# A change to a kernel

A Trainium2 kernel in raw Bass. Each change is traced through the code before it is run; then its result is given, and at the end why.

## The inputs

From the reference program:

~~~python
D_MODEL = 1024
BATCH = 1
SEQ = 256
DEPTH = 2
HEAD_DIM = 64
N_HEADS_A = 8
N_HEADS_B = 8
N_KV_B = 2
GQA_GROUP = N_HEADS_B // N_KV_B
DILATED_BRANCHES = ((128, 1), (512, 4), (2048, 16))
SWA_WINDOW = 128
BLK = 128
ROPE_THETA = 10000.0
D_FF = 3584
N_EXPERTS = 8
TOP_K = 2
RMS_EPS = 1e-5
WIDTH_A = N_HEADS_A * HEAD_DIM
WIDTH_B = N_HEADS_B * HEAD_DIM
KV_WIDTH_B = N_KV_B * HEAD_DIM
MIX_WIDTH = WIDTH_A + WIDTH_B
IN_SIZES = (WIDTH_A, WIDTH_A, WIDTH_A, WIDTH_B, KV_WIDTH_B, KV_WIDTH_B)
IN_WIDTH = sum(IN_SIZES)
IN_SPLITS = tuple(int(c) for c in np.cumsum(IN_SIZES)[:-1])
N_DENSE = (DEPTH + 1) // 2
N_MOE = DEPTH // 2
DEPTH_2 = 1
CTX_LEN = 256
GRID_W = 64
N_HEADS = 8
D_ATTN = N_HEADS * 2 * HEAD_DIM
D_HYENA = D_MODEL
SHORT_CONV = 3
FILTER_EMB = 33
FILTER_ORDER = 64
DECAY_TARGET = 1e-2
FAST_DECAY_PCT = 0.3
SLOW_DECAY_PCT = 1.5
D_FF_2 = 2816
Q_BLOCK = 128
N_MOD = 9
N_PROJ = 3 * D_HYENA + 3 * D_ATTN + 2 * D_MODEL
EPS = 1e-6
_drawn_inputs = setup_inputs
def setup_inputs(seed=0):
    out = dict(first_inputs(seed))
    for name, value in second_inputs(seed + 1).items():
        if name != "x":
            out[name + "_2"] = value
    return out
def setup_inputs(seed=0):
    import zlib
    import numpy as np
    out = dict(_drawn_inputs(seed))
    spreads = {}
    factors = {'mix_norm_a': 3.757,
     'mix_norm_b': 3.913,
     'sinks': 4.783,
     'ffn_norm': 3.191,
     'final_norm': 2.795,
     'b_ada_2': 3.733,
     'norm_g_2': 4.8,
     'hy_conv_b_2': 36.881,
     'filt_b1_2': 4.479,
     'filt_b2_2': 4.377,
     'filt_b3_2': 3.135,
     'filt_freq_2': 8.0,
     'lambda_k1_2': 24.632,
     'subln_g_2': 64.0,
     'lambda_q2_2': 3.835,
     'lambda_k2_2': 6.613}
    for name, (base, spread) in spreads.items():
        noise = np.random.default_rng([zlib.crc32(name.encode()), seed]).standard_normal(out[name].shape)
        drawn = base * np.exp(spread * noise) if base else spread * noise
        out[name] = jnp.asarray(drawn.astype(out[name].dtype))
    for name, factor in factors.items():
        out[name] = (out[name] * factor).astype(out[name].dtype)
    return out
~~~

## The kernel

This version passes the check below. Parts that the changes do not touch are left out, as marked.

~~~python
import math
from contextlib import ExitStack
import numpy as np
import concourse.bass as bass
from concourse import mybir
F32 = mybir.dt.float32
F32R = mybir.dt.float32r
I32 = mybir.dt.int32
U32 = mybir.dt.uint32
ALU = mybir.AluOpType
ACT = mybir.ActivationFunctionType
X = mybir.AxisListType.X
P = 128
# ... lines 14 to 38 left out
def shape_constants():
    L = SEQ
    parts = {}
    parts["ident"] = np.eye(P)
# ... lines 43 to 76 left out
    ph = freq * (t[:P, None] + 0.5)
# ... lines 78 to 103 left out
def build(nc, t, out, AT1, N1, AT2, N2):
    ctx = ExitStack()
    with ctx:
# ... lines 107 to 159 left out
        with nc.sbuf_tensor("arena", [P, AR_N], F32) as arena:
# ... lines 161 to 172 left out
        def ar(off, *shape):
            n = int(np.prod(shape))
            assert off + n <= AR_N, (off, n)
            v = arena[:, off:off + n]
            if len(shape) == 1:
                return v
            if len(shape) == 2:
                return v.rearrange("p (a b) -> p a b", a=shape[0])
            return v.rearrange("p (a b c) -> p a b c", a=shape[0], b=shape[1])
        vec_row = arow[:, :, :].rearrange("p w n -> p (w n)")
        qkT = ar(0, 14, SEQ)
        S = [ar(3584, 4, 384), ar(5120, 4, 384)]
        PT = ar(6656, 4, 384)
        qkv = ar(13072, TILES, QKV)
        kdup = ar(17680, TILES, 2 * P)
# ... lines 188 to 199 left out
        xgT = ar(0, KC, P)
        ye = ar(1024, D)
        sel = ar(2048, TILES, P)
        returned = hT[:, :, :].rearrange("p k n -> p (k n)"), ar(0, TILES * D)
        chosen = ar(2816, TILES, NE)
        xrow = xn[:, 0, :]
        blank = ar(18192, 256)
        sgW, hhW = (hT[:, k:k + 4, :].rearrange("p k n -> p (k n)").rearrange("p (t n) -> p t n", t=TILES) for k in (0, 4))
        KF = ar(0, 4, D)
        folds = [ar(4096, 4, SEQ), xn[:, 1, :].rearrange("p (c n) -> p c n", c=4)]
        c2 = ar(5120, N2)
        H0 = 5120 + N2
        hs, hd, ha = ar(H0, TILES, D), ar(H0 + 2048, TILES, D), ar(H0 + 4096, TILES, D)
        flt = ar(H0 + 6144, 1024)
        decay = ar(H0 + 6144 + 1024, D)
        H0 -= D
        x0T, uT = ar(H0, KC, SEQ), ar(H0 + 2048, KC, SEQ)
        utok = ar(H0 + 4096, TILES, D)
        Y = ar(H0 + 6144, 4, D)
        assert H0 + 6144 + 4096 <= AR_N
        YH = ar(0, TILES, D)
        V2 = ar(2048, 4, D)
        qT2 = ar(6144 + 256, KC, SEQ)
        kT2 = ar(8192 + 256, KC, 2 * SEQ)
        kraw = ar(12288 + 256, 4, D)
        qraw = ar(4096, TILES, D)
        E2 = ar(12288 + 256, 2, 2, 512)
        PT2 = ar(12288 + 256 + 2048, 2, 512)
        O2 = ar(16384 + 256, TILES, D)
        SGh, SGd = xn[:, :, :], ar(4096, TILES, D)
        split_u = [arenaR[:, o:o + 2048].rearrange("p (k n) -> p k n", k=KC) for o in (H0, H0 + 2048)]
        split_h = [hcTR, hTR]
        split_c = [xnR[:, :, :].rearrange("p t n -> p (t n)").rearrange("p (k n) -> p k n", k=KC), hcTR]
        split_x = [xs[:, 1, :, :], hTR]
        x_tok = ar(0, TILES, D)
        Kc, Vc = gateG[:, 0:2, :], cs
        YD = ar(2048, TILES, D)
        def late_dst(nm, tt, n):
            v, c = (YH, n) if nm == "hyo" else (qraw, n) if nm == "q2" else (kraw, n) if n < 2 else (V2, n - 2)
# ... lines 239 to 243 left out
        def qk_dst(i):
            c = 2 * (i % 4)
            return kT2[:, c:c + 2, SEQ:2 * SEQ] if i < 4 else qT2[:, c:c + 2, :] if i < 8 else kT2[:, c:c + 2, 0:SEQ]
        ps = ctx.enter_context(nc.psum_tensor("ps", [P, 8, 512], F32))
# ... lines 248 to 253 left out
        ident = k1("ident")
# ... lines 255 to 269 left out
        pj_act, pj_dve = sem("pj_act"), sem("pj_dve")
# ... lines 271 to 276 left out
        rope_ready, qt_tp, qt_act, qt_dve = (sem(n) for n in ("rope_ready", "qt_tp", "qt_act", "qt_dve"))
# ... lines 278 to 295 left out
        a, b, s, f, ja, jd, q, xc = 0, 0, 0, 0, 0, 0, 0, 0
        ph = {}
        A_LANDED, TILES_THROUGH, landed, through = [], [], [[0, 0], [0, 0]], 0
# ... lines 299 to 307 left out
        def proj(name, nb, tiles=2, by="both", split=False):
            nonlocal ja, jd, q
            ph[name] = dict(a=a, nb=nb, ja=ja, jd=jd, td=through, tiles=tiles, by=by, q=q, name=name)
            q += nb if split else 0
            take(nb, 1, tiles)
            ja += {"both": nb * tiles // 2, "act": nb * tiles}.get(by, 0)
            jd += {"both": nb * tiles // 2, "dve": nb * tiles}.get(by, 0)
# ... lines 315 to 347 left out
        proj("hyo", 2, split=True)
        proj("gt2", 4, by="act", split=True)
        proj("dao", 2, by="dve", split=True)
        proj("wo", 2, by="post", split=True)
        TILES_THROUGH[ph["wo"]["a"]] += 1
        ffn("ff1", NB2)
        NORMS = ["ff0c", "mixc", "mixx"]
        LATE = [(nm, n) for nm, nb in (("z", 6), ("q2", 2), ("kv2", 4), ("hyo", 2), ("gt2", 4), ("dao", 2), ("wo", 2)) for n in range(nb)]
# ... lines 356 to 361 stand in the diff
        call = {n: i for i, n in enumerate(NORMS)}
        XR = {n: i + 1 for i, n in enumerate(["out0", "dense", "out1", "moe", "final", "ff0c", "ff0x"])}
        SQ = {n: i + 1 for i, n in enumerate(["ff0c", "final", "ff0c_out", "mixc", "ff0x_out", "mixx"])}
        PN, at = {}, dict(std=0, xn=0, tp=0, hi=0, lo=0)
        for nm in ("attn0", "mix0", "ffn0", "attn1", "mix1", "ffn1", "ff0x", "ff1"):
# ... lines 367 to 421 left out
        def emptied(p, i, u, tt):
            T = p["tiles"]
            if p["by"] == "both":
                return (pj_act, i * T + (T // 2 * u + tt // 2 + 1 + p["ja"])) if tt % 2 == 0 else (pj_dve, i * T + (T // 2 * u + tt // 2 + 1 + p["jd"]))
            if p["by"] == "act":
                return pj_act, i * (2 * T) + (T * u + tt + 1 + p["ja"])
            return pj_dve, i * (2 * T) + (T * u + tt + 1 + p["jd"])
# ... lines 429 to 438 left out
        def _(sp):
# ... lines 440 to 463 left out
                def A(n, i, u):
                    a0 = p["a"] + u
                    for h in range(2):
                        if isinstance(i, int) and i == 0 and a0 - 2 not in SPLIT:
                            half_free(a0, h)
                        else:
                            sp.wait_ge(A_split, e * (2 * nb) + i * 4 + (2 * (p["q"] + u) - 3 + h))
                        sl = slice(4 * h, 4 * h + 4)
                        sp.dma_start(ringA[:, a0 % 2, sl, 0:FB], w2d(wg)[:, sl, bass.ds(n * FB, FB)]).then_inc(A_full[a0 % 2][h], 16)
                        sp.dma_start(ringA[:, a0 % 2, sl, FB:BW], w2d(wu)[:, sl, bass.ds(n * FB, FB)]).then_inc(A_full[a0 % 2][h], 16)
# ... lines 474 to 504 left out
                def A(e, i, u):
                    a0 = p["a"] + u
                    for h in range(2):
                        if isinstance(e, int) and e == 0 and isinstance(i, int) and i == 0:
                            half_free(a0, h)
                        else:
                            sp.wait_ge(A_split, e * (2 * nb) + i * 4 + (2 * (p["q"] + u) - 3 + h))
                        sl = slice(4 * h, 4 * h + 4)
                        sp.dma_start(ringA[:, a0 % 2, sl, :], w2d((wg, wu)[u](e))[:, sl, bass.ds(i * BW, BW)]).then_inc(A_full[a0 % 2][h], 16)
# ... lines 514 to 614 left out
            load_proj(ph["hyo"], t["w_hy_out_2"])
            load_proj(ph["gt2"], t["w_in_2"], 6 * D)
# ... lines 617 to 627 left out
        def _(pe):
            mm = nc.tensor.matmul
            tr = nc.tensor.transpose
            LOW_ROWS_LAST, LOW_WEIGHTS_LAST = ((0, 0), (0, 1), (1, 0)), ((0, 0), (1, 0), (0, 1))
            def idle_products(n):
                for _ in range(n):
                    mm(ps[:, 0, :], ident, c1[:, 0:BW], start=True, stop=True)
            def norm(c):
                for k in range(KC):
# ... lines 637 to 641 left out
                    if k == 2 and c == call["mixx"]:
                        pe.wait_ge(pj_act, ph["kvc"]["ja"] + 2)
                    for tt in range(TILES):
                        last = tr(ps[:, norm_bank(k), tt * P:(tt + 1) * P], xn[:, tt, k * P:(k + 1) * P], ident)
# ... lines 646 to 649 left out
            def turn_rows(nm, tt, hf):
                p = PN[nm]
                pe.wait_ge(pn_xn, p["xn"] + (2 * hf + tt if p["mixed"] else tt) + 1)
                for j in range(4):
                    last = tr(ps[:, rows_bank(nm, tt, hf), j * P:(j + 1) * P], tokens(nm)[:, tt, (4 * hf + j) * P:(4 * hf + j + 1) * P], ident)
# ... lines 655 to 659 left out
            def project_split(p, nm, after):
                nb, T = p["nb"], p["tiles"]
                if p["ja"]:
                    pe.wait_ge(pj_act, p["ja"])
                    pe.wait_ge(pj_dve, p["jd"])
# ... lines 665 to 688 left out
            def project(p, lhs, bank=lambda u, tt: 4 + 2 * u + tt, last_cols=BW, between=None):
                nb, T = p["nb"], p["tiles"]
                if p["ja"]:
                    pe.wait_ge(pj_act, p["ja"])
                    pe.wait_ge(pj_dve, p["jd"])
# ... lines 694 to 964 left out
            def heads(l):
# ... lines 966 to 970 left out
                def turn_heads(c):
                    pe.wait_ge(rope_ready, 3 * l + (1 if c < 8 else 2 if c < 12 else 3))
                    before = c // 2 - 1 if c < 8 else 3 if c < 10 else c // 2
                    if c >= 4:
                        pe.wait_ge(qt_act if c % 2 == 0 else qt_dve, 7 * l + before)
# ... lines 976 to 978 left out
                    last.then_inc(qt_tp, 1)
                def scores(g):
                    gi = 4 * l + g
                    if gi:
                        pe.wait_ge(nm_ready, gi)
                    for j in range(4):
                        cq, ck, o, _ = head(4 * g + j)
                        mm(ps[:, 4 + j, 0:P], qkT[o:o + HD, cq, 0:P], qkT[o:o + HD, ck, 0:P], start=True, stop=True)
                        last = mm(ps[:, 4 + j, P:384], qkT[o:o + HD, cq, P:SEQ], qkT[o:o + HD, ck, :], start=True, stop=True)
                    last.then_inc(sc_done, 1)
                def turn_weights(g, js):
                    gi = 4 * l + g
                    pe.wait_ge(e_ready, gi + 1)
                    for j in js:
                        if 4 * gi + j >= 2:
                            pe.wait_ge(pt_act if j % 2 == 0 else pt_dve, 2 * gi + j // 2)
                        for q in range(3):
                            last = tr(ps[:, 2 + j % 2, q * P:(q + 1) * P], S[g % 2][:, j, q * P:(q + 1) * P], ident)
# ... lines 997 to 1017 left out
                pe.wait_ge(qt_act, 7 * l + 4)
                pe.wait_ge(qt_dve, 7 * l + 4)
                scores(0)
# ... lines 1021 to 1025 left out
                scores(1)
                spreads(0)
                mods(1)
                pe.wait_ge(qt_act, 7 * (l + 1))
                pe.wait_ge(qt_dve, 7 * (l + 1))
                for g in range(4):
# ... lines 1032 to 1043 left out
                    if g < 2:
                        scores(g + 2)
# ... lines 1046 to 1056 left out
            for g in range(3):
                r = VROWS[g]
                last = tr(ps[:, 7, g * P:g * P + r], vst[0:r, g, :], ident[0:r, 0:r])
            last.then_inc(vt_done, 1)
            for l in range(2):
# ... lines 1062 to 1073 left out
                for _ in range(0 if l else 16):
                    tr(ps[:, 6, 0:P], ident, ident)
# ... lines 1076 to 1126 left out
            def context_tile(q):
                p, tt = ph["kvc"], q % 2
                a0 = p["a"] + q // 2
                if q >= 2:
                    pe.wait_ge(pj_act, p["ja"] + q - 1)
# ... lines 1132 to 1153 left out
            pe.wait_ge(pj_act, ph["kvc"]["ja"])
# ... lines 1155 to 1204 left out
            def turn_u(half):
                for tt in range(TILES):
                    for c in range(4):
                        last = tr(ps[:, 2 * (2 - half) + tt, c * P:(c + 1) * P], folds[half][:, c, tt * P:(tt + 1) * P], ident)
# ... lines 1209 to 1247 left out
            def late(nm, n, h, lhs, low=None):
                p, base = ph[nm], ph["q2"]
                weights_high(p, n, h)
                for tt in range(TILES):
                    before = {("q2", 1): (ut_copied, 4), ("kv2", 0): (pj_dve, base["jd"] + 2) if tt else (pj_act, base["ja"] + 2), ("kv2", 1): (y_ready, 2),
                              ("kv2", 2): (i_used, 4), ("kv2", 3): (pj_dve, base["jd"] + 3) if tt else (pj_act, base["ja"] + 3), ("hyo", 0): (i_used, KC),
                              ("hyo", 1): (pj_dve, base["jd"] + 4) if tt else (pj_act, base["ja"] + 4), ("q2", 0): (z_used, 22)}[nm, n]
# ... lines 1255 to 1269 left out
            pe.wait_ge(pj_act, ph["q2"]["ja"] + 1)
            pe.wait_ge(pj_dve, ph["q2"]["jd"] + 1)
# ... lines 1272 to 1280 left out
                    late("kv2", n, h, split_h)
            for n in range(2):
                for h in range(2):
                    if n == 0:
                        pe.wait_ge(u_high, 4 * (h + 1))
# ... lines 1286 to 1305 stand in the diff
                    pe.wait_ge(s2_exp, n - 1)
# ... lines 1307 to 1312 stand in the diff
                if half == 0 and tile >= 2:
                    pe.wait_ge(pj_act, p["ja"] + tile - 1)
                if tt == 0:
                    weights_high(p, tile // 2, half)
                m = products(p, tile // 2, half, ps[:, bank, :], tt, split_h)
                if half:
                    m.then_inc(tile_done, 1)
# ... lines 1320 to 1330 stand in the diff
                last.then_inc(s2_tp, 1)
                if n + 2 < NU:
                    scores(n + 2)
                pe.wait_ge(s2_pt, n + 1)
                if n:
                    pe.wait_ge(s2_o, n)
                for q in range(4):
                    last = mm(ps[:, 0, 0:P], PT2[:, n % 2, q * P:(q + 1) * P], (V2 if q < 2 else Vc)[:, q % 2, h * P:(h + 1) * P], start=q == 0, stop=q == 3)
                last.then_inc(s2_pv, 1)
            def turn_out(src, at, hf):
                for tt in range(TILES):
                    if at == 0:
                        pe.wait_ge(o_scaled, 2 * hf + tt + 1)
                    for j in range(4):
                        last = tr(ps[:, ot_bank(at, hf, tt), j * P:(j + 1) * P], src[:, tt, (4 * hf + j) * P:(4 * hf + j + 1) * P], ident)
# ... lines 1346 to 1348 left out
            for n in range(2):
                for h in range(2):
                    weights_high(p, n, h)
                    for tt in range(TILES):
                        if n == 0 and h == 0 and tt == 1:
                            pe.wait_ge(s2_o, NU)
                            pe.wait_ge(pj_act, ph["gt2"]["ja"] + 8)
# ... lines 1356 to 1366 left out
            free, p = p["jd"], ph["wo"]
            for n, h, tt in ((0, 0, 0), (0, 0, 1), (0, 1, 0), (1, 0, 0), (1, 1, 0), (0, 1, 1), (1, 0, 1), (1, 1, 1)):
# ... lines 1369 to 1372 left out
                if h == 0:
                    pe.wait_ge(pj_dve, free + 2 * n + tt + 1)
# ... lines 1375 to 1443 left out
        def _(act):
# ... lines 1445 to 1465 left out
            def chunks(c, scale, bias, dst, parts=False):
                for k in range(0, KC, 2):
                    act.wait_ge(nt_tp, 8 * c + k + 1)
                    kw = {} if bias is None else dict(bias=bias(k))
                    A(dst[:, k, :], ps[:, norm_bank(k), 0:SEQ], ACT.Copy if bias is None else ACT.Identity, scale=scale(k), **kw).then_inc(nt_act, 1)
                    if parts and k % 4 == 2:
# ... lines 1472 to 1474 left out
                        A(xs[:, 0, 4 * h:4 * h + 4, :], dst[:, 4 * h:4 * h + 4, :], ACT.Copy).then_inc(xs_high, 1)
# ... lines 1476 to 1483 left out
            def rows_high(nm, tt, hf, scale):
                p = PN[nm]
                act.wait_ge(pn_tp, p["tp"] + rows_at(nm, tt, hf) + 1)
                for j in range(4):
                    k = 4 * hf + j
                    dst = hT[:, k, tt * P:(tt + 1) * P] if p["plain"] else xs[:, 0, k, tt * P:(tt + 1) * P]
                    last = A(dst, ps[:, rows_bank(nm, tt, hf), j * P:(j + 1) * P], ACT.Copy, scale=scale(k))
                last.then_inc(pn_hi, 1)
            def late_high(p, n, h):
                a0 = p["a"] + n
                if not (p["name"] == "wo" and n == 1):
                    act.wait_ge(*((tile_done, TILES_THROUGH[a0 - 1]) if h else (A_lo_free, a0)))
                weight_high(p, n, h)
            def weight_high(p, n, h):
# ... lines 1498 to 1500 left out
                A(high(p["name"], n, h)[:, :, 0:cols], ringA[:, a0 % 2, 4 * h:4 * h + 4, 0:cols], ACT.Copy).then_inc(A_high, 1)
            def copy_out(p, dst, func=ACT.Copy, last_cols=BW, bank=lambda u, tt: 4 + 2 * u + tt, straight=True):
                nb, T = p["nb"], p["tiles"]
                for n, i, u in pairs(act, nb, straight=straight):
                    cols = last_cols if nb % 2 and isinstance(n, int) and n == nb - 1 else BW
                    for tt in range(0, T, 2 if p["by"] == "both" else 1):
                        act.wait_ge(tile_done, i * (2 * T) + (u * T + tt + 1 + p["td"]))
                        A(dst(tt, n, cols), ps[:, bank(u, tt), 0:cols], func).then_inc(pj_act, 1)
            def A_parts(p, e, i, u, h, fresh=False):
# ... lines 1510 to 1516 left out
                A(As[:, h, 0, :, :], ringA[:, (p["a"] + u) % 2, 4 * h:4 * h + 4, :], ACT.Copy).then_inc(A_high, 1)
            def x_parts(src, c, high=xs_high):
# ... lines 1519 to 1523 left out
                for h in range(2):
                    A(xs[:, 0, 4 * h:4 * h + 4, :], src[:, 4 * h:4 * h + 4, :], ACT.Copy).then_inc(high, 1)
            def feed(p, T, e=0, ahead=False, head=1, leads=True, drains=True, before=None, within=None, split_rows=None, early=False):
                nb = p["nb"]
                def hidden(i, u):
                    for tt in range(T):
# ... lines 1530 to 1533 left out
                        A(hds[:, tt if T == 2 else u, 0, :, :].rearrange("p a b -> p (a b)"), ps[:, 2 + tt, 0:FB], ACT.Copy).then_inc(hd_high, 2 // T)
                def body(i, u, last):
# ... lines 1536 to 1541 left out
                    nxt = (i + 1, 0) if u else (i, 1)
                    lead = early and isinstance(i, int) and i == 0 and u == 0
                    if lead:
                        act.wait_ge(A_full[(p["a"] + 1) % 2][0], A_LANDED[p["a"] + 1])
                        A(Bs[:, :, 0, :], by_rows(ringA[:, (p["a"] + 1) % 2, 0:4, :]), ACT.Copy).then_inc(A_high, 1)
                    elif not last or ahead:
                        A_parts(p, e, *nxt, 0)
# ... lines 1549 to 1551 left out
                    if last and drains:
                        act.wait_ge(B_full[b0 % 2], e * (8 * nb) + i * 16 + 16 * (b0 // 2 + 1))
                        A(down_home(p, b0)[0], ringB[:, b0 % 2, :, :], ACT.Copy).then_inc(B_high, 1)
# ... lines 1555 to 1560 left out
                    if not last or ahead:
                        A_parts(p, e, *nxt, 1)
# ... lines 1563 to 1573 left out
                    A(Bs[:, :, 0, :], ringB[:, b0 % 2, :, :], ACT.Copy).then_inc(B_high, 1)
                blocks(act, nb, body, head)
            def spread_row(n, bank=1):
                m, half = n // 2, n % 2
                for q in range(UNITS[n]):
                    act.wait_ge(spread, units_before(n) + q + 1)
                    if m in COL_OF:
                        A(modT[:, COL_OF[m], 4 * half:4 * half + 4, :], ps[:, bank, 0:8].rearrange("p (k w) -> p k w", w=2), ACT.Copy).then_inc(spread_copied, 1)
                    else:
                        A(gateG[:, GATE_OF[m][q][0], half * BW:(half + 1) * BW], ps[:, bank if bank == 1 else bank + q, :], ACT.Copy).then_inc(spread_copied, 1)
            def modulation(n, bank=1):
# ... lines 1585 to 1587 left out
                A(arow[:, n % 2, :], ps[:, bank, :], ACT.Copy).then_inc(row_copied, 1)
            def unit_high(e, i, u, h):
# ... lines 1590 to 1595 left out
                A(As[:, h, 0, :, :], ringA[:, (p["a"] + u) % 2, 4 * h:4 * h + 4, :], ACT.Copy).then_inc(A_high, 1)
            def part_high(e, i, u, T, bank=2):
                p = ph["moe"]
                for tt in range(T):
# ... lines 1600 to 1603 left out
                    A(hds[:, u if T == 1 else tt, 0, :, :].rearrange("p a b -> p (a b)"), ps[:, bank if T == 1 else tt, 0:FB], ACT.Copy).then_inc(hd_high, 2 // T)
            def pair_high(e, i):
# ... lines 1606 to 1610 left out
                A(hds[:, :, 0, :, :], ps[:, 2, :].rearrange("p (u q c) -> p u q c", u=2, q=2), ACT.Copy).then_inc(hd_high, 4)
# ... lines 1612 to 1619 left out
            def down_high(e, i, u, dst=None, back=1):
# ... lines 1621 to 1626 left out
                A(Bs[:, :, 0, :] if dst is None else dst, ringB[:, b0 % 2, :, :], ACT.Copy).then_inc(B_high, 1)
            def all_tokens(e):
                def body(i, u, last):
                    nxt = (i + 1, 0) if u else (i, 1)
# ... lines 1631 to 1640 left out
            def context_high(h):
                act.wait_ge(nt_act, 4 * (call["ff0c"] + 1))
                act.wait_ge(nt_dve, 4 * (call["ff0c"] + 1))
                A(split_c[0][:, 4 * h:4 * h + 4, :], hcT[:, 4 * h:4 * h + 4, :], ACT.Copy).then_inc(xs_high, 1)
            def rows_part(e, h):
                act.wait_ge(xg_ready, 2 * e + (h + 1))
                A(xgs[:, 0, 4 * h:4 * h + 4, :], xgT[:, 4 * h:4 * h + 4, :], ACT.Copy).then_inc(xg_high, 1)
            def keep_y(e):
                act.wait_ge(scattered, 16 * e + 16)
                A(small[:, 354:355], slot_of[:, bass.ds(e, 1), 1].bitcast(F32), ACT.Copy).then_inc(gcol_kept, 1)
                act.wait_ge(gcol_kept, e + 1)
                act.wait_ge(down_done, e * (2 * NB1) + (ph["moe"]["s"] + 2 * NB1))
                A(ye, ps[:, 4:6, :].rearrange("p a b -> p (a b)"), ACT.Copy, scale=small[:, 354:355]).then_inc(acc_free, 1)
            def expert(e):
# ... lines 1655 to 1662 left out
                def body(i, u, last):
# ... lines 1664 to 1666 left out
                    nxt = (i + 1, 0) if u else (i, 1)
                    if not u and not lead:
                        pair_high(e, i - 1)
                    if last and final:
# ... lines 1671 to 1673 left out
                        act.wait_ge(tile_done, e * (2 * NB1) + nxt[0] * 4 + TILES_THROUGH[ph["moe"]["a"] - 1])
# ... lines 1675 to 1708 left out
            for l in range(2):
# ... lines 1710 to 1734 left out
                for n in range(5):
                    cols = FB if n == 4 else BW
                    act.wait_ge(tile_done, p["td"] + 2 * n + 1)
                    A(qkv[:, 0, n * BW:n * BW + cols], ps[:, 4 + 2 * (n % 2), 0:cols], ACT.Copy).then_inc(pj_act, 1)
# ... lines 1739 to 1741 left out
                def heads_out(c):
                    act.wait_ge(qt_tp, 14 * l + c + 1)
                    A(qkT[:, c, :], ps[:, qk_bank(c), 0:SEQ], ACT.Copy).then_inc(qt_act, 1)
# ... lines 1745 to 1772 left out
                for g in range(4):
                    for j in (0, 2):
                        act.wait_ge(pt_done, 4 * (4 * l + g) + j + 1)
                        A(PT[:, j, :], ps[:, 2, 0:384], ACT.Copy).then_inc(pt_act, 1)
# ... lines 1777 to 1810 left out
                nxt = ph["dense"] if l == 0 else ph["moe"]
                if l == 0:
                    A_parts(nxt, 0, 0, 0, 0, fresh=True)
                tile_stats(ffn, 0, x, [(pj_dve, p["jd"] + 3)])
                tile_root(0, 1, D)
                if l == 0:
                    A_parts(nxt, 0, 0, 0, 1, fresh=True)
                for hf in range(1 if l else 2):
                    rows_high(ffn, 0, hf, col(16 + 8 * l))
                tile_stats(ffn, 1, x, [(pj_dve, p["jd"] + 4)])
# ... lines 1821 to 1857 left out
            def x_rows(n):
# ... lines 1859 to 1868 left out
                if n == 4:
                    act.wait_ge(pn_hi, PN["ff0x"]["hi"] + 2)
                    act.wait_ge(pn_lo, PN["ff0x"]["lo"] + 2)
                    for h in range(2):
                        A(split_x[0][:, 4 * h:4 * h + 4, :], hT[:, 4 * h:4 * h + 4, :], ACT.Copy).then_inc(xs_high, 1)
# ... lines 1874 to 1889 left out
            def context_out(q):
                n, tt = q // 2, q % 2
                act.wait_ge(tile_done, ph["kvc"]["td"] + q + 1)
                A((Vc if n < 2 else Kc)[:, tt, (n % 2) * BW:(n % 2 + 1) * BW], ps[:, tt, :], ACT.Copy).then_inc(pj_act, 1)
# ... lines 1894 to 1915 left out
            for h in range(2):
                A(hcTR[:, 4 * h:4 * h + 4, :], hT[:, 4 * h:4 * h + 4, :], ACT.Copy).then_inc(xh_high, 1)
            act.wait_ge(B_low, ph["ff0x"]["b"] + NB2)
            for q in range(0, 8, 2):
# ... lines 1920 to 1922 left out
                A(KF[:, q // 2, 0:512], ps[:, 4 + q % 4, :], ACT.Copy).then_inc(k_copied, 1)
                if q < 4:
                    late_high(ph["z"], 0, q // 2)
            taps = lambda j, c: vcol[:, 1, 24 * j + c:24 * j + c + 1]
            def u_rows(half):
                for tt in range(TILES):
                    act.wait_ge(ut_tp, 2 * half + tt + 1)
                    A(utok[:, tt, half * 512:(half + 1) * 512], ps[:, 2 * (2 - half) + tt, :], ACT.Copy).then_inc(ut_copied, 1)
            for n in range(6):
                nxt = after_block["z", n]
                late_high(*nxt, 0)
# ... lines 1934 to 1940 left out
                late_high(*nxt, 1)
            def linear_part(c):
                if c >= 4:
                    act.wait_ge(i_used, c - 3)
                A(i_tmp(c), uT[:, c, :], ACT.Copy, scale=vcol[:, 0, 112 + c:113 + c]).then_inc(i_lin, 1)
            def filtered_high(c):
                act.wait_ge(i_used, c + 1)
                A(split_u[0][:, c, :], uT[:, c, :], ACT.Copy).then_inc(u_high, 1)
                if c < 4:
                    linear_part(c + 4)
            def late_out(nm, n):
                act.wait_ge(tile_done, ph[nm]["td"] + 2 * n + 1)
                A(late_dst(nm, 0, n), ps[:, LATE_BANK[nm, n], :], ACT.Copy).then_inc(pj_act, 1)
            late_high(ph["q2"], 1, 0)
# ... lines 1955 to 1958 left out
            late_high(ph["q2"], 1, 1)
            late_high(ph["kv2"], 0, 0)
            late_out("q2", 1)
            late_high(ph["kv2"], 0, 1)
            for c in range(2):
                filtered_high(c)
            late_high(ph["kv2"], 1, 0)
# ... lines 1966 to 1968 left out
            late_high(ph["kv2"], 1, 1)
            for c in range(4, 6):
                filtered_high(c)
            late_high(ph["kv2"], 2, 0)
            for c in range(6, KC):
                filtered_high(c)
            late_out("kv2", 1)
            late_high(ph["kv2"], 2, 1)
            for nm, n in LATE[10:14]:
# ... lines 1978 to 1989 stand in the diff
                    act.wait_ge(s2_tp, n - 1)
                for m in range(2):
                    last = A(E2[:, n % 2, m, :], ps[:, 4 + 2 * (n % 2) + m, :], ACT.Exp, bias=small[:, 400 + 2 * (n % 2) + m:401 + 2 * (n % 2) + m],
                             scale=SCALE, accum_out=small[:, 404 + 2 * (n % 2) + m:405 + 2 * (n % 2) + m])
                last.then_inc(s2_exp, 1)
            def head_square(n):
                act.wait_ge(s2_o, n + 1)
                h, tt = n // 2, n % 2
                return A(fnrow[:, n % 8 * P:(n % 8 + 1) * P], O2[:, tt, h * P:(h + 1) * P], ACT.Square, accum_out=small[:, 416 + 8 * tt + h:417 + 8 * tt + h])
            def head_roots(q, heads):
# ... lines 2000 to 2006 stand in the diff
                    act.wait_ge(s2_pv, n - 1)
                A(PT2[:, n % 2, :], ps[:, 2, :], ACT.Copy).then_inc(s2_pt, 1)
                if n % 4 == 2 or n % 4 == 3 and n < 15:
                    late_high(*after_block["gt2", n // 4], n % 2)
                if n < 14:
# ... lines 2012 to 2018 left out
                if n % 2:
                    tile, p = n // 2, ph["gt2"]
                    act.wait_ge(tile_done, p["td"] + tile + 1)
                    b, tt = tile // 2, tile % 2
                    A((SGh if b < 2 else SGd)[:, tt, (b % 2) * BW:(b % 2 + 1) * BW], ps[:, 1 + 2 * tt, :], ACT.Copy).then_inc(pj_act, 1)
            ch.done(head_square(15))
            head_roots(1, slice(7, 8))
            def out_high(at, hf, **kw):
                for tt in range(TILES):
                    act.wait_ge(ot_tp, at + 2 * hf + tt + 1)
                    A(hcTR[:, 4 * hf:4 * hf + 4, tt * P:(tt + 1) * P], ps[:, ot_bank(at, hf, tt), :].rearrange("p (k n) -> p k n", k=4), ACT.Copy, **kw).then_inc(ot_hi, 1)
            out_high(0, 0, scale=small[:, 257:258])
            late_high(ph["dao"], 0, 1)
            out_high(0, 1, scale=small[:, 257:258])
            act.wait_ge(pj_act, ph["gt2"]["ja"] + 8)
# ... lines 2034 to 2037 left out
            late_high(ph["dao"], 1, 0)
            late_high(ph["dao"], 1, 1)
            late_high(p, 0, 0)
            out_high(4, 0)
            late_high(p, 0, 1)
            out_high(4, 1)
            late_high(p, 1, 0)
            late_high(p, 1, 1)
# ... lines 2046 to 2057 left out
            def split_rows(tt):
# ... lines 2059 to 2064 left out
                for hf in range(2):
                    A(xs[:, 0, 4 * hf:4 * hf + 4, sl], hT[:, 4 * hf:4 * hf + 4, sl], ACT.Copy).then_inc(pn_hi, 1)
# ... lines 2067 to 2091 left out
        def _(dve):
# ... lines 2093 to 2142 left out
            def weight_low(p, n, h):
                a0 = p["a"] + n
                cols = FB if p["nb"] % 2 and n == p["nb"] - 1 else BW
                dve.wait_ge(A_high, 2 * (p["q"] + n) + h + 1)
                V.tensor_tensor(ringL[:, a0 % 2, 4 * h:4 * h + 4, 0:cols], ringA[:, a0 % 2, 4 * h:4 * h + 4, 0:cols],
                                f32(high(p["name"], n, h)[:, :, 0:cols]), ALU.subtract).then_inc(A_split, 1)
            def copy_out(p, dst, last_cols=BW, bank=lambda u, tt: 4 + 2 * u + tt):
                nb, T = p["nb"], p["tiles"]
                for n, i, u in pairs(dve, nb, straight=True):
                    cols = last_cols if nb % 2 and n == nb - 1 else BW
                    for tt in range(1, T, 2):
                        dve.wait_ge(tile_done, n * T + tt + 1 + p["td"])
                        V.tensor_copy(dst(tt, n, cols), ps[:, bank(u, tt), 0:cols]).then_inc(pj_dve, 1)
            def add_out(p, n, tt):
                dve.wait_ge(tile_done, 2 * n + tt + 1 + p["td"])
                x_ = x[:, tt, n * BW:(n + 1) * BW]
                V.tensor_tensor(x_, x_, ps[:, 4 + 2 * n + tt, :], ALU.add).then_inc(pj_dve, 1)
# ... lines 2160 to 2172 left out
            def feed(p, T, e=0, ahead=False, head=1, leads=True, drains=True, after=None, within=None, split_rows=None, settles=True, early=False):
# ... lines 2174 to 2180 left out
                def body(i, u, last):
# ... lines 2182 to 2185 left out
                    nxt = (i + 1, 0) if u else (i, 1)
# ... lines 2187 to 2189 left out
                    elif not last or ahead:
                        A_parts(p, e, *nxt, 0)
# ... lines 2192 to 2204 left out
                    if not last or ahead:
                        A_parts(p, e, *nxt, 1)
# ... lines 2207 to 2278 left out
            def expert(e):
# ... lines 2280 to 2288 left out
                def body(i, u, last):
                    lead = first and isinstance(i, int) and i == 0
                    nxt = (i + 1, 0) if u else (i, 1)
# ... lines 2292 to 2373 left out
            for l in range(2):
# ... lines 2375 to 2401 left out
                for n in range(5):
                    cols = FB if n == 4 else BW
                    dve.wait_ge(tile_done, p["td"] + 2 * n + 2)
                    V.tensor_copy(qkv[:, 1, n * BW:n * BW + cols], ps[:, 5 + 2 * (n % 2), 0:cols]).then_inc(pj_dve, 1)
                    if l == 0 and n == 1:
                        wait((table_ready, 2))
                    if n in (1, 2):
                        wait((pj_act, p["ja"] + 2), (pj_dve, p["jd"] + 2))
                        rope_heads(n - 1, 0, 8)
                        if n == 2:
                            dve.sem_inc(rope_ready, 1)
                    if n == 3:
                        wait((pj_act, p["ja"] + 4), (pj_dve, p["jd"] + 4))
                        for tt in range(TILES):
                            rope_heads(tt, 1536, 4)
                        dve.sem_inc(rope_ready, 1)
# ... lines 2418 to 2420 left out
                def heads_out(c):
                    dve.wait_ge(qt_tp, 14 * l + c + 1)
                    V.tensor_copy(qkT[:, c, :], ps[:, qk_bank(c), 0:SEQ]).then_inc(qt_dve, 1)
# ... lines 2424 to 2457 left out
                wait((pj_act, p["ja"] + 5), (pj_dve, p["jd"] + 5))
                for tt in range(TILES):
                    rope_heads(tt, 2048, 1, dup=True)
                dve.sem_inc(rope_ready, 1)
# ... lines 2462 to 2487 left out
                nxt = ph["dense"] if l == 0 else ph["moe"]
# ... lines 2489 to 2498 left out
                if l == 0:
                    for h in range(2):
                        A_parts(nxt, 0, 0, 0, h)
# ... lines 2502 to 2511 left out
                dve.wait_ge(pj_dve, p["jd"] + 4)
# ... lines 2513 to 2567 left out
            with dve.Else():
# ... lines 2569 to 2572 left out
                def all_tokens(e):
                    def body(i, u, last):
                        nxt = (i + 1, 0) if u else (i, 1)
                        if u:
                            gate_times_up(e, i, 2)
                        for h in range(2):
                            unit_low(e, *nxt, h)
# ... lines 2580 to 2673 left out
            for q in range(1, 8, 2):
                wait((k_mm, q + 1), (k_copied, q))
                V.tensor_copy(KF[:, q // 2, 512:D], ps[:, 4 + q % 4, :]).then_inc(k_copied, 1)
                if q < 4:
                    weight_low(ph["z"], 0, q // 2)
# ... lines 2679 to 2690 left out
            for n in range(6):
                nxt = after_block["z", n]
                weight_low(*nxt, 0)
                for c in range(4 * n, 4 * n + 4):
                    if c % 4 == 2 and n < 5:
                        weight_low(*nxt, 1)
# ... lines 2697 to 2710 left out
            weight_low(ph["q2"], 0, 1)
            def late_out(nm, n):
                dve.wait_ge(tile_done, ph[nm]["td"] + 2 * n + 2)
                V.tensor_copy(late_dst(nm, 1, n), ps[:, LATE_BANK[nm, n] + 1, :]).then_inc(pj_dve, 1)
            for half in range(2):
# ... lines 2716 to 2718 left out
                for par in range(2):
# ... lines 2720 to 2727 left out
                    if par == 0:
                        ch.done(last)
                        weight_low(ph[("q2", "kv2")[half]], 1 - half, 0)
# ... lines 2731 to 2736 left out
                weight_low(ph[("q2", "kv2")[half]], 1 - half, 1)
# ... lines 2738 to 2740 left out
            for c in range(KC):
# ... lines 2742 to 2747 left out
                if c == 4:
                    weight_low(ph["kv2"], 1, 0)
                if c:
                    filtered_low(c - 1)
                if c == 6:
                    weight_low(ph["kv2"], 1, 1)
# ... lines 2754 to 2757 left out
            def rotate_late(v, tt):
                ch.done(rotate(v[:, tt, :], v[:, tt, :], 16, 2, cos2[:, tt, :], sin2[:, tt, :]))
                if tt:
                    dve.sem_inc(rope_ready, 1)
# ... lines 2762 to 2769 left out
            kv, hy, base = ph["kv2"], ph["hyo"], ph["q2"]
            weight_low(kv, 2, 0)
            late_out("kv2", 0)
            weight_low(kv, 2, 1)
            late_out("kv2", 1)
            weight_low(kv, 3, 0)
            wait((pj_act, base["ja"] + 2), (pj_dve, base["jd"] + 2), (rope2_in, 16 * 6))
            rotate_late(qraw, 0)
            weight_low(kv, 3, 1)
            late_out("kv2", 2)
            rotate_late(qraw, 1)
            weight_low(hy, 0, 0)
            wait((pj_act, base["ja"] + 4), (pj_dve, base["jd"] + 4))
            rotate_late(kraw, 0)
            weight_low(hy, 0, 1)
            late_out("kv2", 3)
            rotate_late(kraw, 1)
            weight_low(hy, 1, 0)
            late_out("hyo", 0)
            weight_low(hy, 1, 1)
# ... lines 2790 to 2799 stand in the diff
            ch.done(V.tensor_scalar(lam, lam, LAM_INIT, None, ALU.add))
            def rowmax(n):
                m = 2 * (n % 2)
                dve.wait_ge(s2_mm, n + 1)
                ch.done(V.tensor_reduce(small[:, 396 + m:398 + m], ps[:, 4 + m:6 + m, :], X, ALU.max))
# ... lines 2805 to 2809 left out
            def heads_scaled(q, heads):
                dve.wait_ge(s2_o, 14 + 2 * q)
                dve.wait_ge(sl_std, q + 1)
                to, of = (small[:, o:o + 16].rearrange("p (t h) -> p t h", t=TILES)[:, :, heads] for o in (416, 432))
                ch.done(V.reciprocal(to, of))
                for tt in range(TILES):
# ... lines 2816 to 2822 stand in the diff
                ri = small[:, 408 + m:410 + m]
                ch.done(V.reciprocal(ri, small[:, 404 + m:406 + m]))
                ch.done(V.tensor_tensor(ri[:, 1:2], ri[:, 1:2], lam, ALU.mult))
                e0, e1 = E2[:, n % 2, 0, :], E2[:, n % 2, 1, :]
                ch.done(V.tensor_scalar(e1, e1, ri[:, 1:2], None, ALU.mult))
# ... lines 2828 to 2832 left out
                if n % 4 == 3 and n < 15:
                    weight_low(ph["gt2"], n // 4 + 1, 0)
                if n % 4 == 0 and n:
                    weight_low(ph["gt2"], n // 4, 1)
                if n < 14:
                    rowmax(n + 2)
                if n == 14:
                    weight_low(ph["dao"], 0, 0)
# ... lines 2841 to 2851 left out
            def mix(n, tt):
                p, c = ph["dao"], slice(n * BW, (n + 1) * BW)
                dve.wait_ge(tile_done, p["td"] + 2 * n + tt + 1)
                V.tensor_tensor(YD[:, tt, c], ps[:, 4 + 2 * n + tt, :], SGd[:, tt, c], ALU.mult).then_inc(pj_dve, 1)
                dve.wait_ge(pj_dve, p["jd"] + 2 * n + tt + 1)
                V.tensor_tensor(YH[:, tt, c], YH[:, tt, c], YD[:, tt, c], ALU.add).then_inc(y_mixed, 1)
            out_low(0, 0, small[:, 257:258])
            weight_low(ph["dao"], 0, 1)
# ... lines 2860 to 2862 left out
            weight_low(ph["dao"], 1, 0)
# ... lines 2864 to 2866 left out
            weight_low(ph["dao"], 1, 1)
            p = ph["wo"]
            weight_low(p, 0, 0)
# ... lines 2870 to 2872 left out
            weight_low(p, 0, 1)
            out_low(4, 1)
            for h in range(2):
                weight_low(p, 1, h)
# ... lines 2877 to 2946 left out
~~~

## The check

Each version is built for the chip and then run in the instruction-level simulator with its race detector on. The run must end, and the outputs must be finite and agree with the reference within bounds. A version can fail by a data race, a semaphore race, a deadlock, NaN or inf, wrong values, a read of memory that it has not written, or a refusal by the build. The simulator fills memory that was never written with NaN and refuses most reads of bytes that still belong to an earlier tile.

## Change 1, to the kernel above

~~~diff
--- before.py
+++ after.py
@@ -356,6 +356,7 @@
         LATE_BANK = {("q2", 0): 0, ("q2", 1): 2, ("kv2", 0): 2, ("kv2", 1): 4, ("kv2", 2): 0, ("kv2", 3): 2, ("hyo", 0): 6, ("hyo", 1): 4}
         def ot_bank(at, hf, tt):
             return 6 + tt if at == 0 and hf == 0 else 2 * hf + tt
+        TURNS = (0, 4, 8, 1, 5, 9, 2, 6, 10, 3, 7, 11)
         def back(c):
             return ps[:, c // 2 if c < 4 else 6 + (c - 4) // 2, c % 2 * SEQ:(c % 2 + 1) * SEQ]
         after_block = {u: (ph[v[0]], v[1]) for u, v in zip(LATE, LATE[1:])}
@@ -1286,20 +1287,6 @@
                     late("hyo", n, h, split_u, (u_split, 4 * (h + 1)) if n == 0 else None)
             pe.wait_ge(pj_act, ph["q2"]["ja"] + 6)
             pe.wait_ge(pj_dve, ph["q2"]["jd"] + 6)
-            for i in range(12):
-                c = 2 * (i % 4)
-                if i == 4 or i == 8:
-                    pe.wait_ge(rope_ready, 6 + i // 4)
-                if i >= 4:
-                    pe.wait_ge(qt_act if i % 2 == 0 else qt_dve, 14 + i // 2 - 1)
-                for q in range(4):
-                    src = (Kc, qraw, kraw)[i // 4][:, q % 2, (c + q // 2) * P:(c + q // 2 + 1) * P]
-                    last = tr(ps[:, i % 4, q * P:(q + 1) * P], src, ident)
-                last.then_inc(qt_tp, 1)
-            pe.wait_ge(qt_act, 14 + 6)
-            pe.wait_ge(qt_dve, 14 + 6)
-            pe.wait_ge(pj_act, ph["gt2"]["ja"])
-            pe.wait_ge(pj_dve, ph["gt2"]["jd"])
             def scores(n):
                 h, tt = n // 2, n % 2
                 if n >= 2:
@@ -1307,6 +1294,23 @@
                 for m in range(2):
                     last = mm(ps[:, 4 + 2 * (n % 2) + m, :], qT2[HD * m:HD * m + HD, h, tt * P:(tt + 1) * P], kT2[HD * m:HD * m + HD, h, :], start=True, stop=True)
                 last.then_inc(s2_mm, 1)
+            for j in range(12):
+                i = TURNS[j]
+                c = 2 * (i % 4)
+                if j == 1:
+                    pe.wait_ge(rope_ready, 8)
+                if j >= 4:
+                    pe.wait_ge(qt_act if j % 2 == 0 else qt_dve, 14 + j // 2 - 1)
+                if j == 4:
+                    pe.wait_ge(qt_act, 14 + 2)
+                    pe.wait_ge(pj_act, ph["gt2"]["ja"])
+                    pe.wait_ge(pj_dve, ph["gt2"]["jd"])
+                    scores(0)
+                    scores(1)
+                for q in range(4):
+                    src = (Kc, qraw, kraw)[i // 4][:, q % 2, (c + q // 2) * P:(c + q // 2 + 1) * P]
+                    last = tr(ps[:, j % 4, q * P:(q + 1) * P], src, ident)
+                last.then_inc(qt_tp, 1)
             def gates_part(n):
                 p, tile, half = ph["gt2"], n // 2, n % 2
                 tt, bank = tile % 2, 1 + 2 * (tile % 2)
@@ -1320,11 +1324,13 @@
                 elif tt == TILES - 1:
                     m.then_inc(A_lo_free, 1)
             NU = 16
-            scores(0)
-            scores(1)
+            pe.wait_ge(qt_dve, 14 + 5)
             for n in range(NU):
                 h = n // 2
                 gates_part(n)
+                if n == 0:
+                    pe.wait_ge(qt_act, 14 + 6)
+                    pe.wait_ge(qt_dve, 14 + 6)
                 pe.wait_ge(s2_p, n + 1)
                 for q in range(4):
                     last = tr(ps[:, 2, q * P:(q + 1) * P], E2[:, n % 2, 0, q * P:(q + 1) * P], ident)
@@ -1978,12 +1984,16 @@
                 nxt = after_block[nm, n]
                 late_high(*nxt, 0)
                 late_out(nm, n)
-                late_high(*nxt, 1)
-            for i in range(0, 12, 2):
-                act.wait_ge(qt_tp, 28 + i + 1)
-                A(qk_dst(i), ps[:, i % 4, :].rearrange("p (c n) -> p c n", c=2), ACT.Copy).then_inc(qt_act, 1)
+                if (nm, n) != ("hyo", 1):
+                    late_high(*nxt, 1)
+            def turned_out(j):
+                act.wait_ge(qt_tp, 28 + j + 1)
+                A(qk_dst(TURNS[j]), ps[:, j % 4, :].rearrange("p (c n) -> p c n", c=2), ACT.Copy).then_inc(qt_act, 1)
             act.wait_ge(lam_ready, 1)
             A(small[:, 388:390], small[:, 384:386], ACT.Exp).then_inc(lam_ready, 1)
+            turned_out(0)
+            turned_out(2)
+            turned_out(4)
             def weigh(n):
                 act.wait_ge(s2_max, n + 1)
                 if n >= 2:
@@ -2000,7 +2010,11 @@
                 at, to = (small[:, o:o + 16].rearrange("p (t h) -> p t h", t=TILES)[:, :, heads] for o in (416, 432))
                 A(to, at, ACT.Sqrt, scale=1.0 / P, bias=epsc[1e-6]).then_inc(sl_std, 1)
             weigh(0)
+            turned_out(6)
             weigh(1)
+            late_high(ph["gt2"], 0, 1)
+            turned_out(8)
+            turned_out(10)
             for n in range(16):
                 act.wait_ge(s2_tp, n + 1)
                 if n >= 2:
@@ -2790,10 +2804,11 @@
             lambda_sums()
             weight_low(ph["gt2"], 0, 0)
             late_out("hyo", 1)
-            for i in range(1, 12, 2):
-                dve.wait_ge(qt_tp, 28 + i + 1)
-                V.tensor_copy(qk_dst(i), ps[:, i % 4, :].rearrange("p (c n) -> p c n", c=2)).then_inc(qt_dve, 1)
-            weight_low(ph["gt2"], 0, 1)
+            def turned_out(j):
+                dve.wait_ge(qt_tp, 28 + j + 1)
+                V.tensor_copy(qk_dst(TURNS[j]), ps[:, j % 4, :].rearrange("p (c n) -> p c n", c=2)).then_inc(qt_dve, 1)
+            turned_out(1)
+            turned_out(3)
             wait((lam_ready, 2))
             lam = small[:, 390:391]
             ch.done(V.tensor_tensor(lam, small[:, 388:389], small[:, 389:390], ALU.subtract))
@@ -2816,7 +2831,11 @@
                     o_ = O2[:, tt, :].rearrange("p (h d) -> p h d", d=P)[:, heads, :]
                     V.tensor_tensor(o_, o_, to[:, tt, :].unsqueeze(2).broadcast_to([P, heads.stop - heads.start, P]), ALU.mult).then_inc(o_scaled, 1)
             rowmax(0)
+            turned_out(5)
             rowmax(1)
+            for j in (7, 9, 11):
+                turned_out(j)
+            weight_low(ph["gt2"], 0, 1)
             for n in range(16):
                 m = 2 * (n % 2)
                 dve.wait_ge(s2_exp, n + 1)
~~~

### Trace

1. Hunks in diff order.
- Setup: `TURNS`, a permutation of 0..11, interleaving `Kc`, `qraw` and `kraw` turns.
- PE: the 12-turn loop and its closing waits (`qt_act`/`qt_dve` 20, `pj_act`/`pj_dve` at gt2's base) go from before `scores`.
- PE: the loop returns after `scores`, with banks `j % 4`, one `rope_ready` wait of 8, and `scores(0)`, `scores(1)` inside at `j == 4` (banks 4 to 7).
- PE: before the head loop, a wait `qt_dve` 19. After `gates_part(0)`, waits of 20 on both.
- ACT: `late_high(gt2, 0, 1)` moves behind `weigh(1)`. `turned_out(0, 2, 4)` come before `weigh(0)`, 6 after it, and 8 and 10 after `weigh(1)`.
- DVE: `turned_out(1, 3)` come before the lambda work, 5 between the rowmaxes, then 7, 9, 11, then `weight_low(gt2, 0, 1)`.

2. `TURNS`. j = 0, 1, 2 give i = 0, 4, 8. With c = 0 these read `Kc`, `qraw`, `kraw` and go by `qk_dst` to `kT2[:, 0:2, 256:512]`, `qT2[:, 0:2, :]`, `kT2[:, 0:2, 0:256]`. j = 3, 4, 5 give i = 1, 5, 9 with c = 2. j = 9, 10, 11 give i = 3, 7, 11 with c = 6. Every i appears once, and PE, ACT and DVE map through the same tuple.

3. `rope_ready`. The layers leave 6. `rotate_late(qraw, 1)` makes 7 and `rotate_late(kraw, 1)` makes 8. The wait of 8 at j = 1 covers both raw buffers. j = 0 reads `Kc` only, which needs no late rotation. Closed.

4. Turn counters. The bases are `qt_tp` 28 and `qt_act`, `qt_dve` 14. ACT copies even j, DVE odd j. The bank wait for j = 4 is `qt_act` 15 (copy 0), for j = 5 `qt_dve` 15 (copy 1), for j = 6 `qt_act` 16 (copy 2), for j = 10 `qt_act` 18 (copy 6), for j = 11 `qt_dve` 18 (copy 7). Each is the copy of j - 4, so banks 0 to 3 are reused safely within the loop.

5. Does `scores(0)` have its operands? It reads `qT2[.., 0, 0:128]` and `kT2[.., 0, :]`. The writers are copies 0 and 2 on ACT and copy 1 on DVE. Waits PE has met by then: `qt_act` 15, then `pe.wait_ge(qt_act, 14 + 2)`, which covers copies 0 and 2, then `pj_act` and `pj_dve` at gt2's base. No `qt_dve` wait has been met in this loop: the first is 15, at j = 5, after both scores. The earlier `qt_dve` 20 before `scores(0)` is among the removed lines.

6. Might another wait order copy 1 before `scores(0)`? The `pj_dve` value is reached by DVE's `late_out("hyo", 1)`, which stands before `turned_out(1)`, so it says nothing about it. `qt_act` 16 comes from ACT's `turned_out(2)`. ACT's prior waits there are on `qt_tp` and on `lam_ready` 1, for which the producing `lambda_sums()` stands before `turned_out(1)` on DVE. `scores` itself waits only for n >= 2. So the DVE write of `qT2[:, 0:2, :]` and the PE read of `qT2[.., 0, ..]` are unordered. The Trainium skill's architecture overview states that the engines run in parallel and synchronize only through semaphores; none links these two. This is a data race on SBUF.

7. Do the scores' early results damage anything still read? `E2` starts at 12288 + 256 = 12544, and `kraw` starts at the same 12544. `E2[:, 0]` is 1024 words, 12544 to 13568, which is exactly `kraw[:, 0, :]`. `E2[:, 1]` is `kraw[:, 1, :]`. In the old order all turns were finished before `scores`, so the overlay was dead. Now `weigh(0)` on ACT writes `E2[:, 0]` after `turned_out(4)`, while turns j = 5, 8, 11 (i = 9, 10, 11) still read `kraw[:, 0, :]`.

8. Orders for that overlay. `weigh(0)` waits `s2_max` 1, from `rowmax(0)`, which needs only `s2_mm` 1 from `scores(0)`. PE issues j = 5 after the scores, so nothing holds `weigh(0)` behind the reads of j = 5 or j = 8: j = 8 needs `qt_act` 17, copy 4, which is before `weigh(0)` on ACT. Both pairs are races. j = 11 is worse: PE has passed j = 10, whose wait `qt_act` 18 is met by `turned_out(6)`, placed after `weigh(0)`. So j = 11 on every schedule transposes exponentials in place of the keys of heads 6 and 7 for the first 128 positions. Those values are finite and wrong.

9. Can anything stop before these races? ACT: `lam_ready` 1 is produced by DVE before its turns; copies 0 and 2 need j = 0 and 2, which wait only for `rope_ready`. Copy 4 needs j = 4, which needs `qt_act` 16 and hyo's copies, all earlier in the queues. DVE: copies 1 and 3, then `lam_ready` 2 from ACT's Exp, then `rowmax(0)`. Copy 5 needs `qt_dve` 15. PE j = 10 needs copy 6, behind `weigh(0)`, behind `rowmax(0)`, which is available. No cycle appears.

10. Gate weights and banks. `late_high(gt2, 0, 1)` and `weight_low(gt2, 0, 1)` keep their order after half 0, and they precede the loops that handle later halves. `gates_part(0)` uses half 0 of tile 0 and bank 1; `qt_dve` 19 is the fifth DVE copy, j = 9, the last of bank 1. Banks 0, 2 and 3 are covered by the waits of 20. Scores' banks 4 to 7 last held hyo, whose copies are covered by the `pj` waits at gt2's base. No fault here.

11. Other regions. `qraw` (4096 to 6144) overlaps `SGd`, written by ACT only for b >= 2, much later. `PT2` at 14592 lies beyond `kraw[:, 1]`, and its first write follows `s2_tp`, after all turns. These close.

12. Weighing. The build meets no new operand form, and no wait cycle shows. The first fault met is the missing `qt_dve` 15 before `scores(0)`, an unordered write and read of `qT2` that a detector following semaphores reports. The next is `weigh(0)` writing over `kraw` while turns 5 and 8 read it, also races. The certain wrong values of turn 11 come after them. The forecast is a data race, with wrong values as the alternative if the detector lets the earlier pairs by.

Verdict before the run: it fails with a data race (chance of passing: 2 in 100).

### Result

The version failed with a data race.

~~~text
RaceCondition: Single-core race (core 0)
READ(arena) without proper synchronization with prior op WRITE(arena) which is DVE instruction #1395, but this READ is only synchronized with DVE instructions through #1394.
Prior Instruction I-16076 : DVE TensorCopy wait:S[qt_tp]>=30 out=[dt.float32@arena_set+6400:[[18688, 128], [1, 512]]] in=[dt.float32@ps_set+512:[[4096, 128], [1, 512]]]  update:S[qt_dve]++1
Current Instruction I-8993 :  PE Matmult wait:S[pj_dve]>=26 out=[dt.float32@ps_set+2048:[[4096, 128], [1, 512]]] in=[dt.float32@arena_set+8448:[[18688, 64], [1, 512]], dt.float32@arena_set+6400:[[18688, 64], [1, 128]]] start_tensor_calc=True stop_tensor_calc=True tile_size=(64, 128) tile_position=(0, 0) 
~~~

## Trying a fix

Steps 5 and 6 found it: I-16076, at `qt_tp` 30, is copy 1 writing `qT2` (+6400); I-8993 is the product of `scores(0)` reading it after `pj_dve` 26. Steps 7 and 8 add `kraw`. Scores after every `kraw` turn, at `j == 6`, close both.

~~~diff
--- before.py
+++ after.py
@@ -357,5 +357,5 @@
         def ot_bank(at, hf, tt):
             return 6 + tt if at == 0 and hf == 0 else 2 * hf + tt
-        TURNS = (0, 4, 8, 1, 5, 9, 2, 6, 10, 3, 7, 11)
+        TURNS = (0, 4, 8, 9, 10, 11, 1, 5, 2, 6, 3, 7)
         def back(c):
             return ps[:, c // 2 if c < 4 else 6 + (c - 4) // 2, c % 2 * SEQ:(c % 2 + 1) * SEQ]
@@ -1302,6 +1302,5 @@
                 if j >= 4:
                     pe.wait_ge(qt_act if j % 2 == 0 else qt_dve, 14 + j // 2 - 1)
-                if j == 4:
-                    pe.wait_ge(qt_act, 14 + 2)
+                if j == 6:
                     pe.wait_ge(pj_act, ph["gt2"]["ja"])
                     pe.wait_ge(pj_dve, ph["gt2"]["jd"])
~~~

At `j == 6` the bank waits have reached `qt_act` 16 and `qt_dve` 15, so copies 0, 1 and 2 are in. All `kraw` turns are j = 2 to 5, issued before `scores(0)`, so `s2_mm` and `s2_max` hold `weigh(0)` behind them. The scores need only copies queued before `rowmax(0)` and `weigh(0)`, so no cycle appears. The bank counts stay as they are. What remains is an overlay or an order in a left-out line. Chance of passing: 88 in 100.

The patched version passed the check.

The run confirms that the patched version passes, though it was not run on a chip. The patch cures both faults: the missing order and the overlay. It gives up part of the overlap, with six turns before the scores instead of four. A `qt_dve` 15 wait at `j == 4` would mend only the first. No run tested the `kraw` reordering alone. The forecast's `s2_max` link rests on a left-out line in `rowmax`.

## Why change 1 failed

The deciding rule, that engines synchronize only through semaphores, comes from the Trainium skill's architecture overview. Before the change, `qt_dve` 14 + 6 ahead of `scores(0)` protected the read; the change moved it into the head loop. A chip could read here what `qT2` held before copy 1 (not run). The overlay would harm a chip too: j = 11 follows j = 10 on PE, and j = 10 waits for copy 6, which ACT issues after `weigh(0)`.

The trace in hindsight. The forecast was right, by the right cause. Steps 5 and 6 decided it, and they hold. Step 6 rested partly on the left-out body of `lambda_sums()`. The result settles its doubt: no order reached copy 1.

The second fault, steps 7 and 8, was not reported by the run. The patched version lacks it as well: every turn that reads `kraw` is issued before `scores(0)`. Its pass shows no further fault, but it does not test the overlay separately.

To carry over. When work is hoisted above a wait, list each operand's writer and check that a wait, or a chain of waits, still orders that write before the read. Also check which overlaid buffers the hoisted work's consumers now write while the old contents are still being read.
